# A change to a kernel

A Trainium2 kernel in raw Bass. Each change is traced through the code before it is run; then its result is given, and at the end why.

## The inputs

From the reference program:

~~~python
D_MODEL = 2048
BATCH = 1
SEQ = 256
DEPTH = 2
GRID_W = 64
CTX_LEN = 256
D_MIX = D_MODEL
SGU_WIDTH = D_MIX // 2
SGU_GROUPS = 8
SGU_GROUP_DIM = SGU_WIDTH // SGU_GROUPS
CHUNK = 128
ATTN_WIDTH = D_MIX - SGU_WIDTH
HEAD_DIM = 128
N_Q_HEADS = ATTN_WIDTH // HEAD_DIM
N_KV_HEADS = 2
KV_WIDTH = N_KV_HEADS * HEAD_DIM
Q_BLOCK = 128
ROPE_THETA = 10000.0
EPS = 1e-6
SPLIT_POINTS = (
    SGU_WIDTH,
    2 * SGU_WIDTH,
    3 * SGU_WIDTH,
    3 * SGU_WIDTH + ATTN_WIDTH,
    3 * SGU_WIDTH + ATTN_WIDTH + KV_WIDTH,
    3 * SGU_WIDTH + ATTN_WIDTH + 2 * KV_WIDTH,
)
KV_START = SPLIT_POINTS[3]
KV_END = SPLIT_POINTS[5]
D_IN = SPLIT_POINTS[5] + ATTN_WIDTH
CHUNK_2 = 64
N_EVEN = (DEPTH + 1) // 2
N_ODD = DEPTH // 2
ROPE_THETA_2 = 500000.0
NORM_EPS = 1e-5
A_HEADS = 8
A_HEAD_DIM = 128
A_ROPE_DIM = A_HEAD_DIM // 4
A_NOPE_DIM = A_HEAD_DIM - A_ROPE_DIM
A_V_DIM = 128
A_WIDTH = A_HEADS * A_V_DIM
A_Q_RANK = 512
A_KV_RANK = 256
IDX_HEADS = 16
IDX_DIM = 64
def setup_inputs(seed=0):
    out = dict(first_inputs(seed))
    for name, value in second_inputs(seed + 1).items():
        if name != "x":
            out[name + "_2"] = value
    return out
def setup_inputs(seed=0):
    import zlib
    import numpy as np
    out = dict(_drawn_inputs(seed))
    spreads = {}
    factors = {'ctx': 2.713,
     'norm_w': 3.719,
     'b_mod': 3.207,
     'b_sgu': 5.991,
     'v_norm_w': 7.041,
     'q_norm_w': 8.0,
     'k_norm_w': 8.0,
     'norm_xattn_2': 8.0,
     'norm_mem_2': 8.0,
     'final_norm_2': 23.643,
     'dsa_cq_norm_2': 3.555,
     'dsa_ckv_norm_2': 8.0,
     'dsa_kidx_norm_2': 3.547,
     'rwkv_w2_2': 3.675,
     'rwkv_a0_2': 3.6,
     'rwkv_k_k_2': 117.491,
     'rwkv_k_a_2': 17.704,
     'rwkv_ln_w_2': 25.082,
     'rwkv_ln_b_2': 28.987,
     's5_lam_re_2': 64.0,
     's5_lam_im_2': 22.176,
     's5_log_dt_2': 25.2,
     's5_b_re_2': 30.728,
     's5_b_im_2': 31.28,
     's5_c_re_2': 30.744,
     's5_c_im_2': 31.008,
     's5_b_glu_2': 200.0,
     'norm_ffn_2': 8.0,
     's5_w_glu_2': 38.224,
     'odd_w_in_2': 8.0,
     'odd_w_out_2': 8.0,
     's5_d_2': 8.0}
    for name, (base, spread) in spreads.items():
        noise = np.random.default_rng([zlib.crc32(name.encode()), seed]).standard_normal(out[name].shape)
        drawn = base * np.exp(spread * noise) if base else spread * noise
        out[name] = jnp.asarray(drawn.astype(out[name].dtype))
    for name, factor in factors.items():
        out[name] = (out[name] * factor).astype(out[name].dtype)
    return out
~~~

## The kernel

This version passes the check below. Parts that the changes do not touch are left out, as marked.

~~~python
from contextlib import ExitStack, contextmanager
from collections import defaultdict
import numpy as np
import concourse.bass as bass
from concourse import mybir
from concourse.alu_op_type import AluOpType as ALU
ACT = mybir.ActivationFunctionType
AX = mybir.AxisListType.X
F32 = mybir.dt.float32
F32R = mybir.dt.float32r
I32 = mybir.dt.int32
P = 128
D = 2048
SEQ = 256
TT = SEQ // P
# ... lines 16 to 21 left out
EVEN_COLS = 4240
A_COLS = 880
B_W, B_H, B_D = 1024, 16, 64
RC = 32
NRC = SEQ // RC
# ... lines 27 to 37 left out
class Eng:
    def __init__(self, e, sem, own):
        self.e, self.sem, self.own = e, sem, own
        self.cnt, self.seen = defaultdict(int), defaultdict(int)
# ... lines 42 to 44 left out
    def inc(self, ins, name=None):
        name = name or self.own
        ins.then_inc(self.sem(name), 1)
        self.cnt[name] += 1
        self.last = (name, self.cnt[name])
        return ins
    def sync(self):
        self.e.wait_ge(self.sem(self.last[0]), self.at(*self.last))
    def need(self, name, k=1):
        self.seen[name] += k
        self.e.wait_ge(self.sem(name), self.at(name, self.seen[name]))
    def flag(self, name):
        self.sync()
        self.e.nop().then_inc(self.sem(name), 1)
        self.cnt[name] += 1
    @contextmanager
    def loop(self, n, slopes):
        before = {k: self.cnt[k] + self.seen[k] for k in slopes}
# ... lines 63 to 69 left out
        for k, v in slopes.items():
            assert self.cnt[k] + self.seen[k] - before[k] == v, (k, v, self.cnt[k] + self.seen[k] - before[k])
            if self.cnt[k]:
                self.cnt[k] += v * (n - 1)
            else:
                self.seen[k] += v * (n - 1)
# ... lines 76 to 106 left out
def two_blocks(nc, I, out, stop=None, dbg=None, dump=()):
    ctx = ExitStack()
    with ctx:
        sems = {}
        def sem(name):
            if name not in sems:
                sems[name] = ctx.enter_context(nc.semaphore(name))
            return sems[name]
# ... lines 115 to 150 left out
        stat2 = sb("stat2", [P, 80])
# ... lines 152 to 165 left out
        a_d = dram("a_d", (NRC, B_H, RC, RC))
        t_d = dram("t_d", (NRC, B_H, RC, RC))
        kbv_d = dram("kbv_d", (SEQ, 2, 3, CH))
        o_d = dram("o_d", (SEQ, B_W))
# ... lines 170 to 175 left out
        def view(off, *shape):
            return shaped(big[:, off:off + int(np.prod(shape))], *shape)
# ... lines 178 to 295 left out
        hb = view(8192, TT, EVEN_COLS)
        ya = view(16672, TT, 1024)
        d_q = view(18720, TT, 1024)
        d_qi = view(20768, TT, 1024)
        d_qt = view(22816, 8, SEQ)
        d_qit = view(24864, 8, SEQ)
        d_v = view(26912, TT, 1024)
        d_kt = view(4096, 8, SEQ)
        d_uk = view(6144, 2, 8, HD)
        d_cqt = view(28960, 4, SEQ)
        d_ckt = view(29984, 2, SEQ)
        d_kid = view(0, TT, P)
        d_kit = view(256, 2 * SEQ)
        d_score = view(768, TT, SEQ)
        d_work = view(1280, TT, SEQ)
        d_bias = view(1792, TT, SEQ)
        d_ckw = view(2304, 256)
        d_kiw = view(2560, 64)
        d_krt = view(2624, SEQ)
        d_tmp = view(2880, 1024)
        d_top = view(3904, 8)
        def dsa_units():
            return [dict(q=d_qt[:, h, t * P:(t + 1) * P], k=d_kt[:, h, :],
                         v=[d_v[:, j, h * HD:(h + 1) * HD] for j in range(TT)],
                         out=ya[:, t, h * HD:(h + 1) * HD], gated=False, bias=d_bias[:, t, :])
                    for t in range(TT) for h in range(8)]
        R0, K0, V0, WL0, AL0, GL0 = 880, 1904, 2928, 3952, 4016, 4080
        w_sh = view(18720, TT, 3360)
        w_ar = view(18720, 8, NRC, 2, RC)
        w_bk = view(22816, 8, NRC, 2, RC)
        w_row = view(0, 5, B_W)
        w_mu = [view(6144, 2048), view(25440, 1312)]
        w_t = view(5120, 3, B_W)
        w_t4 = view(26912, B_W)
        w_lt = view(27936, 4, P)
        w_w2 = view(28448, 2, B_W)
        w_g2a = view(0, 2, B_W)
        w_tt = view(0, 64, RC)
        w_kbv = [view(2048 + 1024 * i, 2, 8, B_D) for i in range(2)]
        w_G = [view(26912, 8, 2, RC), view(5120, 8, 2, RC)]
        w_z = view(27936, CH)
        w_A = view(5120, RC, RC)
        w_T = view(6144, RC, RC)
        w_tm = view(0, RC, RC)
        w_a = view(2048, 2, 8 * RC)
# ... lines 341 to 347 stand in the diff
        s_h = [view(20480, S5_STEP, 2, PAIRS), view(8192, S5_STEP, 2, PAIRS)]
        s_u = view(16384, TT, D)
        s_C = view(16384, PAIRS, 2, 32)
        s_lam = view(28672, 12, PAIRS)
        s_l2 = view(29440, 2, 2, PAIRS)
        s_car = view(29696, 3, 2, PAIRS)
        s_ld = view(30080, P)
        s_lr = view(30208, 2, P)
        s_br = view(20480, PAIRS, 16)
        s_bi = view(21504, PAIRS, 16)
        s_be = [view(22528 + 2048 * i, PAIRS, 2, 16) for i in range(2)]
        s_cn = [view(26624 + 1024 * i, KT, 64) for i in range(2)]
        s_ce = [view(12288 + 2048 * i, KT, 2, 64) for i in range(2)]
        s_zs = pair(20480, KT, SEQ)
        s_pre = view(12288, KT, SEQ)
        s_sig = view(16384, TT, D)
        prob_turns = []
        block = ctx.enter_context(nc.Block())
        @block.sync
        def _(sp):
            q = 0
            freed, full = 0, 0
            free_at = []
            def load(g, w_cols, s, slot):
                kt = g.chunk_slots()[s]
                src = g.w[s * KS * P:(s * KS + kt) * P, :].rearrange("(q p) n -> p q n", p=P)
                n0, width = w_cols
                sp.dma_start(ring[:, slot, 1, 0:kt, 0:width], src[:, :, bass.ds(n0, width)]) \
                    .then_inc(sem(f"ring_full{slot}"), 16)
            for st in stages:
                for g in gemms[st]:
                    for c in range(g.n):
                        for s in range(g.slots):
                            for j in range(1 + len(g.riders)):
                                if s < g.slots - 1:
                                    freed += 1
                                    free_at.append(("ring_free", freed))
                                else:
                                    free_at.append(("gemm_full", full + (c + 1) * g.tiles + j))
                    full += g.n * g.tiles + len(g.riders)
                    per = g.body * g.slots
                    def plain(c):
                        nonlocal q
                        for s in range(g.slots):
# ... lines 392 to 420 left out
        def _(pool):
            L = Eng(pool, sem, "pool_step")
            def dma(dst, src, name):
                with nc.allow_non_contiguous_dma(reason="small constant"):
                    pool.dma_start(dst, src).then_inc(sem(name), 16)
            def row(src, n):
                return src.rearrange("(o n) -> o n", o=1).to_broadcast([P, n])
# ... lines 428 to 435 left out
            dma(invf[:, :], row(I["const_invf"], 24), "consts")
            dma(frame[:, :], row(I["start_frame_2"], 1), "consts")
            for l in range(2):
                dma(qk_w[:, l, 0], row(I["q_norm_w"][l], HD), "consts")
                dma(qk_w[:, l, 1], row(I["k_norm_w"][l], HD), "consts")
            dma(x4_in[:, 0:2], I["x"][0].rearrange("(t p) d -> p t d", p=P), "x_in")
            dma(x4_in[:, 2:4], I["ctx"][0].rearrange("(t p) d -> p t d", p=P), "x_in")
            for l in range(2):
# ... lines 444 to 462 left out
                dma(vnw_row, row(I["v_norm_w"][l].rearrange("g d -> (g d)"), B1_HALF), "vnw_in")
# ... lines 464 to 470 left out
                dma(gate_b, row(I["b_mod"][l, 2 * D:3 * D], D), "gate_in")
# ... lines 472 to 475 left out
            if "even" in stages:
# ... lines 477 to 480 left out
                dma(d_ckw, row(I["dsa_ckv_norm_2"][0], 256), "dsa_in")
                dma(d_kiw, row(I["dsa_kidx_norm_2"][0], 64), "dsa_in")
                L.need("uk_zero")
                for rt in range(2):
                    dma(d_uk[:, rt, :, 32:128], I["dsa_w_uk_2"][0][rt * P:(rt + 1) * P], "dsa_in")
                L.need("dqt_ready")
                dma(w_sh[1:P, 0], hb[0:P - 1, 0, A_COLS:], "shift_in0")
                L.need("kt_ready")
                dma(w_mu[0], row(I["rwkv_mu_2"][0, 0:2048], 2048), "mu_in")
                L.need("bias_ready")
                dma(w_mu[1], row(I["rwkv_mu_2"][0, 2048:3360], 1312), "mu_in")
                L.need("dsa_done")
                dma(w_sh[0:1, 1], hb[P - 1:P, 0, A_COLS:], "shift_in")
                dma(w_sh[1:P, 1], hb[0:P - 1, 1, A_COLS:], "shift_in")
                for j, name in enumerate(("w0", "a0", "k_k", "k_a")):
                    dma(w_row[:, j], row(I[f"rwkv_{name}_2"][0], B_W), "rwkv_in")
                dma(w_row[:, 4], row(I["rwkv_r_k_2"][0].rearrange("h d -> (h d)"), B_W), "rwkv_in")
                dma(w_w2[0:64, 0], I["rwkv_w2_2"][0], "rwkv_in")
                dma(w_w2[0:64, 1], I["rwkv_a2_2"][0], "rwkv_in")
                for t in range(TT):
                    L.need("arbk_ready")
                    for j, src in enumerate((hb[:, t, K0:K0 + B_W], w_t4, hb[:, t, V0:V0 + B_W])):
                        by_half = src.rearrange("p (h o d) -> p o h d", o=2, d=B_D)
                        for o in range(2):
                            dma(kbv_d[t * P:(t + 1) * P, o, j].rearrange("s (h d) -> s h d", d=B_D), by_half[:, o], "kbv_out")
                L.need("rows_done")
                dma(w_g2a[:, 0], I["rwkv_g2_2"][0, 0:P], "g2_in")
                dma(w_g2a[0:32, 1], I["rwkv_g2_2"][0, P:160], "g2_in")
                for c in range(NRC):
                    L.need("a_ready")
                    for o in range(2):
                        dma(a_d[c].rearrange("(h o) s t -> o s h t", o=2)[o],
                            w_a[64 * o:64 * o + RC, c % 2].rearrange("p (h t) -> p h t", t=RC), f"a_out{c % 2}")
                for j in range(2):
                    pool.wait_ge(sem(f"a_out{j}"), 16 * NRC)
                dma(w_A.rearrange("p s t -> p (s t)"), a_d.rearrange("c h s t -> (c h) (s t)"), "solve_in")
                L.need("solved")
                dma(t_d.rearrange("c h s t -> (c h) (s t)"), w_T.rearrange("p s t -> p (s t)"), "t_out")
                pool.wait_ge(sem("t_out"), 16)
                pool.wait_ge(sem("kbv_out"), 16 * 6 * TT)
                by_unit = t_d.rearrange("c h s t -> (c h) s t").rearrange("(u o) s t -> o s u t", o=2)
                def chunk_in(c):
                    for o in range(2):
                        for j, (r, x) in enumerate(((0, 0), (RC, 0), (0, 1))):
                            dma(w_kbv[c % 2][64 * o + r:64 * o + r + RC, x].rearrange("p h d -> p (h d)"),
                                kbv_d[c * RC:(c + 1) * RC, o, j], f"kbv_in{c % 2}")
                for o in range(2):
# ... lines 528 to 533 stand in the diff
                        dma(o_d[c * RC:(c + 1) * RC].rearrange("s (h o d) -> o s h d", o=2, d=B_D)[o],
# ... lines 535 to 546 stand in the diff
                if l == 1 and "odd" in stages:
                    L.need("lr_free")
                    for s, d in ((I["s5_lam_re_2"], s_lr[0:64, 0]), (I["s5_lam_im_2"], s_lr[0:64, 1])):
                        dma(d, s[0].rearrange("(r g) p -> r (g p)", g=2), "lam_in")
                    dma(s_ld, row(I["s5_log_dt_2"][0], P), "lam_in")
                    L.need("s5_free")
                    for s, d in ((I["s5_b_re_2"], s_br), (I["s5_b_im_2"], s_bi)):
                        dma(d, s[0].rearrange("(r g) p i -> (g p) r i", g=2), "s5_in")
                    for s, d in ((I["s5_c_re_2"], s_cn[0]), (I["s5_c_im_2"], s_cn[1])):
                        dma(d, s[0].rearrange("g i p -> (g i) p").rearrange("(k c) p -> c k p", c=P), "s5_in")
                    L.need("x_norm_odd")
                    dma(x_d.rearrange("(t p) d -> p t d", p=P), x4, "x_out")
                    pool.wait_ge(sem("x_out"), 32)
                    L.need("s5_done")
                    dma(x4, x_d.rearrange("(t p) d -> p t d", p=P), "x_back")
                if f"xat{l}" in stages:
                    L.need("mem_free")
                    dma(memb, I["mem_2"][0].rearrange("(t p) d -> p t d", p=P), "mem_in")
            if "final" in stages:
                L.need("fin_free")
                dma(view(8192, D), row(I["final_norm_2"], D), "fin_in")
                for t in range(TT):
                    L.need("y_ready")
                    dma(out[0, t * P:(t + 1) * P], xn2[:, t], "y_out")
                pool.wait_ge(sem("y_out"), 16 * TT)
        @block.tensor
        def _(pe):
            E = Eng(pe, sem, "pe_step")
            owners, given = [], defaultdict(int)
            given["act_free"] = 4
            q = 0
            tp_owners, tp_given = [], defaultdict(int)
            def begin(owner):
                g = len(owners)
                if g >= 4:
                    pe.wait_ge(sem(owners[g - 4][0]), owners[g - 4][1])
                given[owner] += 1
                owners.append((owner, given[owner]))
                return acc[g % 4]
            def mod_product(g, bank, kk, slot, k):
                at = 32 * (kk % 4)
                return pe.matmul(bank[at:at + 32, :], silu_c[:, kk, :], ring[:, slot, 1, k, :], start=(kk < 4), stop=(kk >= g.kt - 4))
            def gemm(g, lhs, hook=None):
                nonlocal q
# ... lines 591 to 735 left out
            def block1(l):
# ... lines 737 to 747 left out
                for t in range(tiles):
                    E.need("vn_ready")
                    for half in range(2):
# ... lines 751 to 755 left out
                        E.inc(mm, "unit_full")
# ... lines 757 to 766 left out
                for c in range(4):
                    for cond_ in (1, 0):
                        bank = begin("dve_free")
                        E.inc(pe.matmul(bank[:, :], sel8[:, cond_, :], gate[0:8, 0, c * CH:(c + 1) * CH], start=True, stop=True),
                              "unit_full")
                E.need("feat_ready")
                gemm(g_out, feat_lhs(feat4))
            def even():
# ... lines 775 to 779 left out
                for t in range(TT):
                    turn([hb[:, t, j * P:(j + 1) * P] for j in range(4)])
                    turn([hb[:, t, 512 + j * P:512 + (j + 1) * P] for j in range(2)])
                    turn([d_kid[:, t, :], hb[:, t, 768:800]])
# ... lines 784 to 788 left out
                for h in range(8):
# ... lines 790 to 792 left out
                    E.inc(mm, "unit_full")
# ... lines 794 to 800 left out
                for t in range(TT):
                    for hp in range(8):
                        bank = begin("act_free")
                        E.inc(pe.matmul(bank[:, :], d_qit[:, hp, t * P:(t + 1) * P], d_kit, start=True, stop=True), "unit_full")
# ... lines 805 to 808 left out
                for t in range(TT):
                    E.need("src_ready")
                    for src in (ya[:, t, :], hb[:, t, R0:R0 + B_W]):
# ... lines 812 to 815 left out
            def rwkv():
                pe.wait_ge(sem("rwkv_in"), 16 * 7)
                for t in range(TT):
                    E.need("lora_ready")
                    turn([hb[:, t, WL0:WL0 + 64], hb[:, t, AL0:AL0 + 64]])
                    E.need("lora_t")
                    for j in range(2):
                        for half in range(2):
                            bank = begin("dve_free")
                            E.inc(pe.matmul(bank[:, :], w_lt[0:64, j, :], w_w2[0:64, j, half * CH:(half + 1) * CH],
                                            start=True, stop=True), "unit_full")
                    E.need("sig_ready")
                    for half in range(2):
                        bank = begin("act_free")
                        E.inc(pe.matmul(bank[:, :], tri[:, :], w_t[:, 0, half * CH:(half + 1) * CH], start=True, stop=True),
                              "unit_full")
# ... lines 832 to 835 left out
                    E.inc(mm, "unit_full")
                    E.need("arbk_ready")
                    for a in (w_t[:, 1, :], hb[:, t, R0:R0 + B_W], w_t4, hb[:, t, K0:K0 + B_W]):
# ... lines 839 to 841 left out
                for t in range(TT):
                    turn([hb[:, t, GL0:GL0 + P], hb[:, t, GL0 + P:GL0 + 160]])
                    E.need("lora_t")
                    for half in range(2):
# ... lines 846 to 848 left out
                        E.inc(pe.matmul(bank[:, :], w_lt[0:32, 3, :], w_g2a[0:32, 1, cs], start=False, stop=True), "unit_full")
                def heads(owner, products, rows_out=RC, at=0):
                    banks = [begin(owner) for _ in range(2)]
                    for hp in range(8):
                        for o in range(2):
# ... lines 854 to 858 left out
                            if hp == 7:
                                E.inc(mm, "unit_full")
                ks = [slice(0, 64), slice(64, 128)]
                ts = [slice(0, RC), slice(64, 64 + RC)]
                two = [slice(0, 2 * RC), slice(64, 64 + 2 * RC)]
                for c in range(NRC):
# ... lines 865 to 871 left out
                for c in range(NRC):
# ... lines 873 to 878 left out
                    heads("dve_free", lambda hp, o: state(hp, o, 0) + [(w_G[c % 2][ts[o], hp, 0, :], kbv[ts[o], 1, hp, :])])
                    if c < NRC - 1:
                        within(c + 1)
                    E.need("z_ready")
                    heads("dve_free", lambda hp, o: [(w_tt[ts[o], c * 8 + hp, :], w_z[ts[o], hp * 64:hp * 64 + 64])], at=RC)
                    E.need("u_ready")
                    if c < NRC - 1:
# ... lines 886 to 904 left out
            def ffn(l):
                turn_all(lambda t: xn2[:, t, :], TT, D)
                E.need("feat_ready")
                for half in range(2):
                    g_up, g_down = gemms[f"ffn{l}"][2 * half:2 * half + 2]
                    def turn_hidden(c, i):
                        if c == 0:
                            return
                        for t in range(TT):
                            E.need("sq_ready")
                            bank = tp[len(tp_owners) % 4]
                            E.seen["raw_ready"] += 1
# ... lines 917 to 933 left out
            def odd():
# ... lines 935 to 951 left out
                for b in range(NB + 1):
                    if b < NB:
                        ts = slice(b * S5_STEP, (b + 1) * S5_STEP)
                        for k0 in range(0, KT, per_bank // 2):
                            banks = [begin("act_free") for _ in range(4)]
                            for j in range(4):
                                rows = slice(32 * j, 32 * j + 32)
                                for n in range(per_bank):
                                    k, ri = k0 + n // 2, n % 2
                                    mm = pe.matmul(banks[j][:, n * S5_STEP:(n + 1) * S5_STEP],
                                                   s_B[rows, k, ri, :], s_ut[rows, k, ts], start=True, stop=True)
                                E.inc(mm, "unit_full")
# ... lines 964 to 968 left out
                    if b:
                        E.need("scan_done")
                        for k0 in range(0, KT, per_bank):
# ... lines 972 to 978 left out
                            E.inc(mm, "unit_full")
# ... lines 980 to 999 left out
        def _(act):
# ... lines 1001 to 1009 left out
            def skip(name, k):
                nonlocal g_n
                E.seen[name] += k
# ... lines 1013 to 1072 left out
            def square_sums(src, junk, tiles, eps_col):
# ... lines 1074 to 1076 left out
                E.inc(f(stat2[:, 0:tiles], stat[:, 0:tiles], ACT.Sqrt, bias=eps[:, eps_col:eps_col + 1], scale=1.0 / D), "sd_ready")
            def root(n, n0=0):
                E.need("ms_ready")
                E.inc(f(stat2[:, n0:n], stat[:, n0:n], ACT.Sqrt), "sd_ready")
            def attend(units):
# ... lines 1082 to 1106 left out
                E.seen["pv_full"] += min(n, 2)
# ... lines 1108 to 1128 left out
            def project(item, to_mix=None):
# ... lines 1130 to 1132 left out
                if kind == "mod":
                    def keep(c, cs, t, bank):
                        if n >= 2:
                            if MODS[n - 2][1] < 8:
                                E.seen["cols_full"] = max(E.seen["cols_full"], sum(c < 8 for _, c in MODS[:n - 1]))
                                act.wait_ge(sem("cols_full"), E.seen["cols_full"])
# ... lines 1139 to 1162 left out
            def block1(l):
# ... lines 1164 to 1194 left out
                for item in b1_items[l]:
                    project(item, to_mix)
                    if item[0] == "kv":
                        root(8 * tiles)
                E.flag("proj_done")
                root(72, 32)
                skip("unit_full", 2 * g_out.tiles)
                attend(b1_units(l))
                hi_parts(tiles, D, feat4)
                skip("unit_full", 8)
                stream(g_out)
            def even():
# ... lines 1207 to 1210 left out
                def to_hb(c, cs, t, bank):
                    if c == 7 and t == 1:
                        E.need("x_out", 16)
                    E.inc(f(hb[:, t, cs], bank, ACT.Copy), "act_free")
                evac(g_in, to_hb)
                E.flag("even_h")
                root(6)
# ... lines 1218 to 1221 left out
                for h in range(8):
                    E.inc(f(d_kt[:, h, :], take("unit_full")[:, 0:SEQ], ACT.Copy), "act_free")
# ... lines 1224 to 1228 left out
                for n in range(TT * 8):
                    bank = take("unit_full")
                    if n >= 4:
                        E.need("rl_used")
                    E.inc(f(slots[n % 4], bank, ACT.Relu), "act_free")
                    E.flag("rl_ready")
                E.need("rl_used", 4)
                attend(dsa_units())
                for t in range(TT):
                    if t == 0:
                        E.need("mix_done")
                        for u in range(TT):
                            E.inc(f(hb[:, u, GL0:GL0 + 160], hb[:, u, GL0:GL0 + 160], ACT.Sigmoid))
                    E.inc(f(hb[:, t, WL0:WL0 + 64], hb[:, t, WL0:WL0 + 64], ACT.Tanh), "lora_ready")
                    skip("unit_full", 4)
                    E.need("pre_sig")
                    E.inc(f(w_t[:, 0], w_t[:, 0], ACT.Sigmoid))
                    E.inc(f(w_t4, w_t4, ACT.Sigmoid), "sig_ready")
                    root(B_H)
                    banks = [take("unit_full") for _ in range(3)]
                    E.need("einv_go")
                    for half in range(2):
                        ins = f(w_t[:, 2, half * CH:(half + 1) * CH], banks[half][:, :], ACT.Exp, scale=DECAY)
                        E.inc(ins, "einv_ready")
                    E.need("einc_go")
                    for half in range(2):
                        E.inc(f(w_t[:, 2, half * CH:(half + 1) * CH], banks[half][:, :], ACT.Exp, scale=-DECAY), "act_free")
                    E.inc(f(w_pc[:, :, t * 4:t * 4 + 4], banks[2][:, 0:32].rearrange("p (h c) -> p h c", c=4), ACT.Exp,
                            scale=-DECAY), "act_free")
                    E.inc(f(w_t[:, 0], w_t[:, 0], ACT.Exp, scale=-DECAY), "eexc_ready")
                E.need("kbv_out", 16 * 6 * TT)
                for t in range(TT):
                    for half in range(2):
                        E.inc(f(hb[:, t, K0 + half * CH:K0 + (half + 1) * CH], take("unit_full")[:, :], ACT.Copy), "act_free")
                E.flag("gate_ready")
                skip("unit_full", 2 * NRC)
                skip("unit_full", 4)
                for c in range(NRC):
                    skip("unit_full", 10 if c < NRC - 1 else 4)
                    if c >= 2:
                        E.need(f"o_out{c % 2}", 32)
                    banks = [take("unit_full") for _ in range(2)]
                    for o in range(2):
# ... lines 1272 to 1278 stand in the diff
                g_q, g_kv, g_o = gemms[f"xat{l}"]
                E.need("x_ready")
                square_sums(lambda t: x4[:, t], lambda t: xn2[:, t], TT, 1)
                hi_parts(TT, D, feat)
                evac(g_q, lambda c, cs, t, bank: E.inc(f(xa_q[:, t], bank, ACT.Copy), "act_free"))
                E.need("mem_in", 16)
                square_sums(lambda t: memb[:, t], lambda t: xn2[:, t], TT, 1)
                hi_parts(TT, D, feat)
                evac(g_kv, lambda c, cs, t, bank: E.inc(f(xa_kv[:, t, c * CH:(c + 1) * CH], bank, ACT.Copy), "act_free"))
                E.flag("xqk_ready")
                attend(xat_units())
                hi_parts(TT, 512, xa_ot)
                stream(g_o)
            def ffn(l):
                E.need("x_ready")
                square_sums(lambda t: x4[:, t], lambda t: xn2[:, t], TT, 1)
                hi_parts(TT, D, feat)
                def relu2(c, cs, t, bank):
                    dst = HID[c % 2][:, t]
                    E.inc(f(dst, bank, ACT.Relu), "act_free")
                    E.sync()
                    E.inc(f(dst, dst, ACT.Square), "sq_ready")
                for half in range(2):
                    g_up, g_down = gemms[f"ffn{l}"][2 * half:2 * half + 2]
                    evac(g_up, relu2, counts=("sq_ready", "raw_ready", "hi_ready"))
                    hi_parts(TT, CH, lambda t, k, n: hidden(g_up.n - 1, 0, 0, t))
                    stream(g_down)
            def odd():
                g_in, g_glu, g_out = gemms["odd"]
                E.need("x_ready")
                square_sums(lambda t: x4[:, t], lambda t: xn2[:, t], TT, 1)
                hi_parts(TT, D, feat)
                E.need("s5_ang")
                E.inc(f(s_lam[:, 2], s_lam[:, 2], ACT.Exp), "s5_dt")
                E.need("s5_ang")
                E.inc(f(s_lam[:, 3], s_lam[:, 3], ACT.Exp))
                E.inc(f(s_lam[:, 5], s_lam[:, 5], ACT.Sin))
                E.inc(f(s_lam[:, 6], s_lam[:, 6], ACT.Sin), "s5_trig")
                evac(g_in, copy_to(s_u))
                E.flag("s_u_ready")
                NB = SEQ // S5_STEP
                per_bank = CH // S5_STEP
                for b in range(NB + 1):
                    if b < NB:
                        if b == 1:
                            E.need("c_ready")
                        for k0 in range(0, KT, per_bank // 2):
                            for j in range(4):
                                bank = take("unit_full")
# ... lines 1328 to 1330 left out
                    if b:
                        ts = slice((b - 1) * S5_STEP, b * S5_STEP)
                        for h, k0 in enumerate(range(0, KT, per_bank)):
                            skip("unit_full", 1)
                            E.need("y_ready_s5")
                            E.inc(f(s_ut[:, k0:k0 + per_bank, ts], stage[:, h].rearrange("p (k t) -> p k t", t=S5_STEP),
# ... lines 1337 to 1367 left out
        def _(dve):
# ... lines 1369 to 1375 left out
            def skip(name, k):
                nonlocal g_n
                E.seen[name] += k
# ... lines 1379 to 1384 left out
            def tt(out, a, b, op, name=None):
                return E.inc(dve.tensor_tensor(out, a, b, op), name)
            def ts(out, a, s1, s2, op0, op1=None, name=None):
                ins = dve.tensor_scalar(out, a, s1, s2, op0, op1) if op1 is not None else dve.tensor_scalar(out, a, s1, s2, op0)
                return E.inc(ins, name)
# ... lines 1390 to 1397 left out
            def norm(src, dst, tiles, name="src_ready"):
                E.need("sd_ready")
                E.inc(dve.reciprocal(stat2[:, 0:tiles], stat2[:, 0:tiles]))
                E.sync()
                for t in range(tiles):
                    ts(dst(t), src(t), stat2[:, t:t + 1], None, ALU.mult, name=name)
# ... lines 1404 to 1484 left out
            def attend(units):
                nonlocal g_n, t_n
                n = len(units)
                for i in range(n + 2):
                    if i < n:
                        u, s = units[i], i % 2
                        nk = u["k"].shape[-1]
                        if u["bias"] is None:
# ... lines 1493 to 1497 left out
                            ts(att_s[:, s:s + 1], att_s[:, 4 + s:5 + s], -HD ** -0.5, None, ALU.mult, name="nmax_ready")
                        else:
# ... lines 1500 to 1504 left out
                            ts(att_s[:, s:s + 1], att_s[:, 4 + s:5 + s], -1.0, None, ALU.mult, name="nmax_ready")
                    if 0 <= i - 1 < n:
                        E.need("tp_full")
                        t_n += 1
                        E.inc(dve.reciprocal(att_s[:, 8 + (i - 1) % 4:9 + (i - 1) % 4], att_s[:, 2 + (i - 1) % 2:3 + (i - 1) % 2]))
                    if i >= 2:
# ... lines 1511 to 1515 left out
                        else:
                            ts(u["out"], bank[:, 0:HD], att_s[:, r:r + 1], None, ALU.mult, name="dve_free")
                E.sync()
            def wrap(ang, r, rc):
# ... lines 1520 to 1522 left out
                ts(rc, ang, 1.0 / TWO_PI, magic, ALU.mult, ALU.add)
                E.sync()
                ts(rc, rc, -magic, None, ALU.add)
# ... lines 1526 to 1531 left out
                ts(rc, r, TWO_PI / 4, TWO_PI / 2, ALU.add, ALU.is_gt)
                E.sync()
                ts(rc, rc, -TWO_PI, TWO_PI / 4, ALU.mult, ALU.add)
# ... lines 1535 to 1537 left out
                for v in (r, rc):
                    ts(v, v, top, -top, ALU.min, ALU.max)
            if "load" in stages:
# ... lines 1541 to 1551 left out
                for t in range(TT):
                    ts(angle[:, 2, 24 * t:24 * t + 24], invf[:, :], stat[:, t:t + 1], None, ALU.mult)
# ... lines 1554 to 1557 left out
            def project(item, hook=None):
# ... lines 1559 to 1567 left out
                if kind == "mod":
                    if n < 8:
                        stream(mods[n])
                    else:
                        E.seen["gemm_full"] += 1
# ... lines 1573 to 1592 left out
            def block1(l):
# ... lines 1594 to 1598 left out
                def gate_u(c, i):
# ... lines 1600 to 1603 left out
                    if c == 5:
# ... lines 1605 to 1608 left out
                        ts(stat[:, 0:8 * tiles], stat[:, 0:8 * tiles], 1.0 / HD, 1e-6, ALU.mult, ALU.add, "ms_ready")
                        E.flag("stage_free")
                def norm_v():
                    E.need("sd_ready")
                    E.inc(dve.reciprocal(stat2[:, 0:8 * tiles], stat2[:, 0:8 * tiles]))
                    E.sync()
                    for t in range(tiles):
                        v = blocks(vb[:, t], HD)
                        tt(v, v, along(stat2[:, t * 8:t * 8 + 8], HD), ALU.mult)
# ... lines 1618 to 1642 left out
                for t in range(tiles):
                    for half in range(2):
                        bank = take("unit_full")
# ... lines 1646 to 1653 left out
                ts(stat[:, 32:72], stat[:, 32:72], 1.0 / HD, 1e-6, ALU.mult, ALU.add, "ms_ready")
                E.need("sd_ready")
                E.inc(dve.reciprocal(stat2[:, 32:72], stat2[:, 32:72]))
                E.sync()
                for t in range(4):
                    k = blocks(kvb[:, t, 0:256], HD)
                    parts = [(k, 2, stat2[:, 64 + t * 2:66 + t * 2], 1)]
                    if t < tiles:
                        parts.append((blocks(qb[:, t], HD), 8, stat2[:, 32 + t * 8:40 + t * 8], 0))
# ... lines 1663 to 1697 left out
                for c in range(4):
                    for cond_ in (1, 0):
                        cs = slice(c * CH, (c + 1) * CH)
                        tt(gate[:, cond_, cs], take("unit_full")[:, :], gate_b[:, cs], ALU.add, "dve_free")
# ... lines 1702 to 1721 left out
            def even():
# ... lines 1723 to 1732 left out
                for t in range(TT):
                    for j, (c0, cw) in enumerate(((0, 512), (512, 256), (800, 64))):
                        v = hb[:, t, c0:c0 + cw]
# ... lines 1736 to 1740 left out
                        ts(s, s, 1.0 / cw, 1e-5, ALU.mult, ALU.add)
                E.flag("ms_ready")
                E.need("sd_ready")
                E.inc(dve.reciprocal(stat2[:, 0:6], stat2[:, 0:6]))
# ... lines 1745 to 1747 left out
                for t in range(TT):
                    for j, (c0, cw) in enumerate(((0, 512), (512, 256), (800, 64))):
                        v = hb[:, t, c0:c0 + cw]
                        dst = v if j < 2 else d_kid[:, t, 0:64]
                        ts(dst, v, stat2[:, 3 * t + j:3 * t + j + 1], None, ALU.mult)
# ... lines 1753 to 1755 left out
                    ts(hb[:, t, 864:880], hb[:, t, 864:880], 0.25 * 0.125, None, ALU.mult)
                    E.sync()
                    rotate(hb[:, t, 768:784].unsqueeze(1), hb[:, t, 784:800].unsqueeze(1),
# ... lines 1759 to 1775 left out
                skip("unit_full", 8)
# ... lines 1777 to 1789 left out
                for t in range(TT):
                    score = d_score[:, t]
                    for hp in range(8):
                        E.need("rl_ready")
                        r = slots[(t * 8 + hp) % 4]
                        for o in range(2):
                            h = 2 * hp + o
                            w = hb[:, t, 864 + h:865 + h]
                            name = "rl_used" if o else "dve_step"
                            if h == 0:
                                ts(score, r[:, 0:SEQ], w, None, ALU.mult)
# ... lines 1801 to 1815 left out
                    ts(d_bias[:, t], work, TAKEN, None, ALU.is_equal)
                    E.sync()
                    ts(d_bias[:, t], d_bias[:, t], -1.0, 1e30, ALU.add, ALU.mult)
                skip("unit_full", 16)
# ... lines 1820 to 1826 left out
            def rwkv():
# ... lines 1828 to 1831 left out
                for t in range(TT):
                    if t:
                        E.need("shift_in", 32)
                    parts = [(hb[:, t, A_COLS + c0:A_COLS + c0 + cw], w_sh[:, t, c0:c0 + cw], mu)
# ... lines 1836 to 1847 left out
                for t in range(TT):
                    T0, T1, T2, T4 = w_t[:, 0], w_t[:, 1], w_t[:, 2], w_t4
                    r, k, v = (hb[:, t, o:o + B_W] for o in (R0, K0, V0))
# ... lines 1851 to 1856 left out
                    for dst, b in ((T0, w0), (T4, a0)):
                        for half in range(2):
                            cs = slice(half * CH, (half + 1) * CH)
                            tt(dst[:, cs], take("unit_full")[:, :], b[:, cs], ALU.add, "dve_free")
# ... lines 1861 to 1863 left out
                    means(stat[:, 0:B_H], T1, B_H, B_D, T2)
                    E.sync()
                    ts(stat[:, 0:B_H], stat[:, 0:B_H], 1e-24, None, ALU.max, name="ms_ready")
                    E.need("sd_ready")
                    E.inc(dve.reciprocal(stat2[:, 0:B_H], stat2[:, 0:B_H]))
                    E.sync()
                    tt(blocks(T1, B_D), blocks(T1, B_D), along(stat2[:, 0:B_H], B_D), ALU.mult)
# ... lines 1871 to 1878 left out
                    E.inc(dve.tensor_reduce(w_bon[:, t], blocks(T2, B_D), AX, ALU.add))
                    tt(T4, T4, T1, ALU.mult)
                    E.flag("einv_go")
                    banks = [take("unit_full") for _ in range(3)]
# ... lines 1883 to 1898 left out
                for t in range(TT):
# ... lines 1900 to 1903 left out
                    skip("unit_full", 2)
                E.need("gate_ready")
                strict, upto = (lambda o, n: over(mask32[64 * o:64 * o + RC, 0:RC], n)), (lambda o, n: over(mask32[64 * o:64 * o + RC, RC:], n))
                for c in range(NRC):
                    if c >= 2:
                        E.need(f"a_out{c % 2}", 32)
                    for o in range(2):
                        rs = slice(64 * o, 64 * o + RC)
                        bank = take("unit_full")
# ... lines 1913 to 1916 left out
                E.inc(dve.memset(flat_t, 0.0))
                E.sync()
                E.inc(dve.memset(flat_t[:, 0:RC * RC:RC + 1], 1.0))
                E.sync()
                for i in range(1, RC):
                    tt(w_tm[:, 0:i, 0:i], w_T[:, 0:i, 0:i], over(w_A[:, 0:i, i], i), ALU.mult)
                    E.sync()
                    E.inc(dve.tensor_reduce(w_T[:, 0:i, i], w_tm[:, 0:i, 0:i], AX, ALU.add, negate=True))
                    E.sync()
                E.flag("solved")
                rs = [slice(64 * o, 64 * o + RC) for o in range(2)]
                us = [slice(64 * o + RC, 64 * o + 2 * RC) for o in range(2)]
                def within(c):
                    G = w_G[c % 2]
                    for o in range(2):
                        bank = take("unit_full")[rs[o], :].rearrange("p (h a t) -> p h a t", a=2, t=RC)
                        for a, m in ((0, strict), (1, upto)):
                            tt(G[rs[o], :, a, :], bank[:, :, a, :], m(o, 8), ALU.mult, "dve_free" if a else None)
                    for o in range(2):
                        bank = take("unit_full")[us[o], 0:8 * RC]
                        tt(G[us[o], :, 1, :], blocks(bank, RC), over(mask32[us[o], RC:], 8), ALU.mult, "dve_free")
                    E.flag("G_ready")
                within(0)
                for c in range(NRC):
                    for o in range(2):
                        E.inc(dve.tensor_copy(w_z[rs[o]], take("unit_full")[rs[o], :]), "dve_free")
                    E.flag("z_ready")
                    if c < NRC - 1:
                        within(c + 1)
                    for o in range(2):
                        ts(w_kbv[c % 2][us[o], 1].rearrange("p h d -> p (h d)"), take("unit_full")[us[o], :], -1.0, None,
                           ALU.mult, name="dve_free")
                    E.flag("u_ready")
                    if c < NRC - 1:
                        new = w_st[(c + 1) % 2]
                        for o in range(2):
                            ks = slice(64 * o, 64 * o + 64)
                            old, dst = (w[ks].rearrange("p h d -> p (h d)") for w in (w_st[c % 2], new))
                            bank = take("unit_full")[ks, :]
                            if c == 0:
                                E.inc(dve.tensor_copy(dst, bank), "dve_free")
                            else:
                                tt(dst, old, bank, ALU.add, "dve_free")
                        E.sync()
# ... lines 1961 to 1968 stand in the diff
                    E.sync()
                    ts(m, m, 1.0 / B_D, None, ALU.mult)
                    E.sync()
                    tt(blocks(o, B_D), blocks(o, B_D), along(m, B_D), ALU.subtract)
# ... lines 1973 to 1992 stand in the diff
                    tt(o, o, g, ALU.mult, "src_ready")
                    E.sync()
                E.flag("rwkv_done")
            def xat(l):
                g_q, g_kv, g_o = gemms[f"xat{l}"]
                E.flag("mem_free")
                norm(lambda t: x4[:, t], lambda t: xn2[:, t], TT)
                turn_split(feat, TT, D, lambda t: col(f"norm_xattn{l}"))
                stream(g_q)
                norm(lambda t: memb[:, t], lambda t: memb[:, t], TT)
                turn_split(feat, TT, D, lambda t: col(f"norm_mem{l}"))
                stream(g_kv)
                for t in range(TT):
                    for dst in (xa_qt, xa_kt):
                        E.inc(dve.tensor_copy(dst[:, :, t * P:(t + 1) * P],
                                              turned()[:, :].rearrange("p (k t) -> p k t", t=P)), "tp_free")
                E.flag("qkt_ready")
                attend(xat_units())
                for t in range(TT):
                    E.inc(dve.nop(), "src_ready")
                turn_split(xa_ot, TT, 512)
                residual(g_o)
            def ffn(l):
                if l == 0:
                    E.flag("lr_free")
                norm(lambda t: x4[:, t], lambda t: xn2[:, t], TT)
                turn_split(feat, TT, D, lambda t: col(f"norm_ffn{l}"))
                for half in range(2):
                    g_up, g_down = gemms[f"ffn{l}"][2 * half:2 * half + 2]
                    def hidden(c, i):
                        at = 4 * (c - 1)
                        if c == 0:
                            return
                        if not isinstance(i, int):
                            at = i * (4 * g_up.body) + at
                        parts = [hid_t.at_reg(at, 4, slice(t * P, (t + 1) * P)) for t in range(TT)]
                        for d in parts:
                            bank = turned()[:, :].rearrange("p (k t) -> p k t", t=P)
                            E.inc(dve.tensor_copy(d.raw, bank), "raw_ready")
                        for d in parts:
                            take_rest(d)
                    stream(g_up, hidden, ("tp_full", "raw_ready", "hi_ready", "dve_step"))
                    hidden(g_up.n, 0)
                    E.flag("feat_ready")
                    residual(g_down, done=half == 1)
            def odd():
# ... lines 2039 to 2052 left out
                ts(lam(0), lam(0), -1e-4, None, ALU.min)
# ... lines 2054 to 2067 left out
                ts(lam(9), lam(7), -1.0, None, ALU.add)
                E.sync()
                E.inc(dve.reciprocal(lam(10), lam(10)))
# ... lines 2071 to 2083 left out
                ts(s_l2[:, 1, 1], lam(8), -1.0, None, ALU.mult)
# ... lines 2085 to 2096 left out
                for ri in range(2):
                    for g in range(2):
                        ts(s_ce[ri][:, :, g, :], s_cn[ri], gmask[:, g:g + 1], -1.0 if ri else 1.0, ALU.mult, ALU.mult)
# ... lines 2100 to 2132 left out
                for b in range(NB + 1):
                    if b < NB:
                        skip("unit_full", 2 * KT * S5_STEP * 4 // CH)
# ... lines 2136 to 2140 left out
                    if b:
                        ts_ = slice((b - 1) * S5_STEP, b * S5_STEP)
                        for h, k0 in enumerate(range(0, KT, per_bank)):
# ... lines 2144 to 2149 left out
                            bank = take("unit_full")[:, :].rearrange("p (k t) -> p k t", t=S5_STEP)
# ... lines 2151 to 2240 left out
~~~

## The check

Each version is built for the chip and then run in the instruction-level simulator with its race detector on. The run must end, and the outputs must be finite and agree with the reference within bounds. A version can fail by a data race, a semaphore race, a deadlock, NaN or inf, wrong values, a read of memory that it has not written, or a refusal by the build. The simulator fills memory that was never written with NaN and refuses most reads of bytes that still belong to an earlier tile. The race detector takes semaphore waits and drains, with what follows from them, as order. Queue order serves between TensorE's matmuls and transposes, except in the row-tile case below; on another engine it does not order a compute instruction's write after an earlier compute instruction's read, whatever the distance. It also counts as data races, when nothing orders them, two engines on one PSUM bank and 32-partition quadrant, reads included; two matmuls from different row tiles of one tiling mode into one bank and quadrant; and two Pool instructions in which different Q7 cores both read or both write the same 16 partitions, the cores being counted from each operand's start partition. A wait on an engine's compute instruction covers its earlier compute instructions. Most reads of SBUF or PSUM bytes last written under another tensor's name are refused, padding included.

## Change 1, to the kernel above

~~~diff
--- before.py
+++ after.py
@@ -341,7 +341,7 @@
         w_st = [view(7168 + 512 * i, 8, B_D) for i in range(2)]
         w_pc = sb("w_pc", [P, 8, NRC])
         w_bon = sb("w_bon", [P, TT, B_H])
-        w_ln = view(0, 2, B_W)
+        w_ln = [view(4096, B_W), view(6144, B_W)]
         w_o = stage
         s_B = view(0, KT, 2, P)
         s_ut = view(4096, KT, SEQ)
@@ -528,6 +528,8 @@
                     dma(w_tt[64 * o:64 * o + RC], by_unit[o], "t_in")
                 chunk_in(0)
                 chunk_in(1)
+                dma(w_ln[0], row(I["rwkv_ln_w_2"][0], B_W), "ln_in")
+                dma(w_ln[1], row(I["rwkv_ln_b_2"][0], B_W), "ln_in")
                 for c in range(NRC):
                     L.need("o_ready")
                     for o in range(2):
@@ -535,12 +537,11 @@
                             w_o[64 * o:64 * o + RC, c % 2].rearrange("p (h d) -> p h d", d=B_D), f"o_out{c % 2}")
                     if c + 2 < NRC:
                         chunk_in(c + 2)
-                for j in range(2):
-                    pool.wait_ge(sem(f"o_out{j}"), 16 * NRC)
-                for t in range(TT):
-                    dma(hb[:, t, R0:R0 + B_W], o_d[t * P:(t + 1) * P], "o_in")
-                dma(w_ln[:, 0], row(I["rwkv_ln_w_2"][0], B_W), "o_in")
-                dma(w_ln[:, 1], row(I["rwkv_ln_b_2"][0], B_W), "o_in")
+                    if c == NRC // 2 or c == NRC - 1:
+                        t = c // (NRC - 1)
+                        for j in range(2):
+                            pool.wait_ge(sem(f"o_out{j}"), 16 * (c + (c + j + 1) % 2) if t == 0 else 16 * NRC)
+                        dma(hb[:, t, R0:R0 + B_W], o_d[t * P:(t + 1) * P], f"o_in{t}")
                 L.need("rwkv_done")
                 dma(x4, x_d.rearrange("(t p) d -> p t d", p=P), "x_back")
             for l in range(2):
@@ -1272,7 +1273,8 @@
                         ts = slice(64 * o, 64 * o + RC)
                         E.inc(f(w_o[ts, c % 2], banks[o][ts, :], ACT.Copy), "act_free")
                     E.flag("o_ready")
-                root(2 * B_H)
+                for t in range(TT):
+                    root((t + 1) * B_H, t * B_H)
                 hi_parts(TT, D, feat_e)
                 stream(g_out)
             def xat(l):
@@ -1961,8 +1963,10 @@
                         tt(new, new, along(w_pc[:, :, c], B_D), ALU.mult)
                         E.flag("st_ready")
                     skip("unit_full", 2)
-                E.need("o_in", 64)
-                for t in range(TT):
+                dve.wait_ge(sem("unit_full"), E.seen["unit_full"])
+                E.need("ln_in", 32)
+                for t in range(TT):
+                    E.need(f"o_in{t}", 16)
                     o = hb[:, t, R0:R0 + B_W]
                     m = stat[:, t * B_H:(t + 1) * B_H]
                     E.inc(dve.tensor_reduce(m, blocks(o, B_D), AX, ALU.add))
@@ -1973,20 +1977,18 @@
                     E.sync()
                     means(m, o, B_H, B_D, w_t[:, 0])
                     E.sync()
-                    ts(m, m, 1.0 / B_D, 64e-5, ALU.mult, ALU.add)
-                    E.sync()
-                E.flag("ms_ready")
-                E.need("sd_ready")
-                E.inc(dve.reciprocal(stat2[:, 0:2 * B_H], stat2[:, 0:2 * B_H]))
-                E.sync()
-                for t in range(TT):
-                    o, g, v = (hb[:, t, x:x + B_W] for x in (R0, K0, V0))
+                    ts(m, m, 1.0 / B_D, 64e-5, ALU.mult, ALU.add, name="ms_ready")
+                    g, v = (hb[:, t, x:x + B_W] for x in (K0, V0))
                     tt(blocks(w_t[:, 0], B_D), blocks(v, B_D), along(w_bon[:, t], B_D), ALU.mult)
+                    E.need("sd_ready")
+                    sd = stat2[:, t * B_H:(t + 1) * B_H]
+                    E.inc(dve.reciprocal(sd, sd))
+                    E.sync()
                     tt(blocks(o, B_D), blocks(o, B_D), along(stat2[:, t * B_H:(t + 1) * B_H], B_D), ALU.mult)
                     E.sync()
-                    tt(o, o, w_ln[:, 0], ALU.mult)
-                    E.sync()
-                    tt(o, o, w_ln[:, 1], ALU.add)
+                    tt(o, o, w_ln[0], ALU.mult)
+                    E.sync()
+                    tt(o, o, w_ln[1], ALU.add)
                     E.sync()
                     tt(o, o, w_t[:, 0], ALU.add)
                     E.sync()
~~~

### Trace

1. The diff, hunk by hunk.
 - `w_ln` changes from one view at 0 to two views, `view(4096, B_W)` and `view(6144, B_W)`.
 - Pool: two loads into `w_ln` on the new semaphore `ln_in`, after the first two `chunk_in` calls.
 - Pool: the `o_d` read-back moves into the chunk loop, at c == 4 and c == 7, with waits on `o_out0` and `o_out1` and new semaphores `o_in0` and `o_in1`.
 - ACT: `root(2 * B_H)` becomes two roots, over columns 0:16 and 16:32.
 - DVE: `o_in` >= 64 is replaced by a `unit_full` wait, `ln_in` 32 and `o_in{t}` 16.
 - DVE: the two tail loops are fused, with `ms_ready` and `sd_ready` once per t.

2. Do the `w_ln` views sit on live bytes? In columns, `w_tt` is 0..2048, the two `w_kbv` are 2048..4096, and `w_G[1]` is 8*2*32 = 512 wide at 5120..5632. `w_A` is 5120..6144, `w_T` is 6144..7168, and `w_st` is 7168..8192. `w_ln[0]` is 4096..5120, whose earlier holder is `w_row[:, 4]`. Pool passed `L.need("rows_done")` and `L.need("solved")` long before; the `rows_done` flag itself is in left-out lines, but `solved` is flagged by DVE after its work on those rows. `w_ln[1]` is 6144..7168, the old `w_T`. Its last reader is the `t_out` DMA, and `pool.wait_ge(sem("t_out"), 16)` stands before the loads. Both places are free.

3. Is `ln_in` counted correctly? Two DMAs of 16 make 32, and DVE waits for 32, the full total. Each load covers 128 partitions by 1024, the shape that `tt(o, o, w_ln[0], ALU.mult)` reads. This is sound.

4. DVE scratch `w_t[:, 0]` is `view(5120, ...)`, columns 5120..6144, and overlaps `w_G[1]`. PE reads `w_G[1]` in chunk 7. The removed `E.need("o_in", 64)` formerly ordered this through ACT and Pool. The new line is `dve.wait_ge(sem("unit_full"), E.seen["unit_full"])`. In chunk 7 DVE takes 2 for z and 2 for u, then `skip("unit_full", 2)` counts the two output banks. ACT counts the same: skip 4, take 2. The wait therefore covers the last output matmuls, and with them the reads of `w_G[1]`. It closes.

5. Is the destination of the early read-back free at c == 4? `hb[:, 0, R0:R0 + B_W]` was read by PE transposes and by DVE in the preparation. Those precede the chunk products, which reach ACT through `unit_full` and Pool through `o_ready`. ACT's gate copies go to K0, not R0. Pool holds five `o_ready` counts by then. The overwrite is ordered.

6. Which chunks does the t = 0 read need? Rows 0..127 with RC = 32 are chunks 0, 1, 2 and 3. Chunk 4 writes rows 128..159, which are disjoint. Each chunk issues two DMAs (o = 0, 1), each adding 16 to `o_out{c % 2}`, so 32 per chunk.

7. The `o_out` values by hand.
 - c = 0: `o_out0` is to reach 32.
 - c = 1: `o_out1` is to reach 32.
 - c = 2: `o_out0` 64.
 - c = 3: `o_out1` 64.
 - c = 4: `o_out0` 96 when both new DMAs have landed.
 The Pool wait at c = 4, t = 4 // 7 = 0, is `16 * (c + (c + j + 1) % 2)`. For j = 1 this is 16 * (4 + 6 % 2) = 64, exactly the total issued on `o_out1`. For j = 0 it is 16 * (4 + 5 % 2) = 80.

8. Is 80 a defined point on `o_out0`? Before chunk 4's store, ACT ran `E.need(f"o_out{c % 2}", 32)` for c = 2 and c = 4, so it waited for 64 before writing `w_o[.., 0]` and flagging `o_ready`. So 64 stands when Pool issues chunk 4's two stores. Both stores are then in flight on the same semaphore, taking it from 64 to 96. The value 80 lies halfway: either the o = 0 store or the o = 1 store can supply it, or a mixture of their engine increments. "DMA: Bandwidth & Descriptors" in the Trainium skill says that DMAs in flight sharing a semaphore can satisfy an intermediate count before one given DMA has landed, and that two DMAs through the same engine or queue are not ordered in completion. No wait stands between the two stores. This is a wait that different increments can meet.

9. Does it also corrupt data? Chunks 0 and 2 had landed by the ACT wait of 64, passed on by `o_ready`. Chunks 1 and 3 are covered by the full 64 on `o_out1`. The bytes that the t = 0 read-back takes are therefore ordered whichever store of chunk 4 lands first. No data race and no wrong value follows; the fault is in the semaphore alone.

10. Correction check on the neighbours: are such partial waits elsewhere in the printed code? `kbv_out` is waited at 16 * 6 * TT, `t_out` at 16, `shift_in` at 32 and `a_out{j}` at 16 * NRC, all full totals of what is issued. ACT's `o_out` waits are multiples of 32, before the next pair on that parity is issued. The 80 is the only printed wait that falls inside a pair in flight.

11. At c = 7, t = 7 // 7 = 1 and both waits are 16 * 8 = 128. Each parity has four chunks of 32, which is 128. The `o_d` rows 128..255 are complete. `o_in0` and `o_in1` each receive one DMA and are waited at 16.

12. Can Pool or ACT get stuck? At c = 4 Pool has already run `chunk_in(6)`, and the waited stores are already issued; nothing they need depends on a later Pool instruction. ACT's roots follow its chunk loop, and DVE's `ms_ready` for t = 0 needs only `o_in0`, `ln_in` and `unit_full`. DVE gives two `ms_ready` and takes two `sd_ready`, against ACT's two roots. There is no cycle.

13. The fused tail. `means(m, o, B_H, B_D, w_t[:, 0])` is followed by `E.sync()`, so the bonus product may overwrite the scratch. `ts(... name="ms_ready")` is the last write of `m`, and ACT reads it after the increment. The reciprocal follows `sd_ready` and works on `stat2` columns t*16..t*16+16, written by `root((t + 1) * B_H, t * B_H)`. The `E.sync()` after it also covers the bonus product before `tt(o, o, w_t[:, 0], ALU.add)`. The sync ending the loop body orders t = 1's scratch write after t = 0's last read. All operands are SBUF tensors on DVE or ACT.

14. Weighing. Memory placement, data order and counts hold everywhere traced. The remaining fault is the `o_out0` >= 80 wait, met by either of two unordered stores each adding 16. It arises on every build of the program, so a detector of semaphore races should report it at chunk 4. The uncertainty is whether the detector counts two stores from one issuing queue as unordered increments. The forecast is a semaphore race.

Verdict before the run: it fails with a semaphore race (chance of passing: 25 in 100).

### Result

The version failed with a semaphore race.

~~~text
SemaphoreRace: Pool (I-3204) waits for semaphore $156 o_out0 >= 80, which can be met by Pool (I-3195) (incremented it to 80) and also by Pool (I-3196) (incremented it to 96): on hardware the wait may pass after either.
~~~

## Trying a fix

Step 8 found it: I-3195 and I-3196 are chunk 4's two unordered stores, taking `o_out0` from 64 through 80 to 96. The added parity term lacks its factor of two stores. Doubling it gives 96, the full total, and keeps 64 on `o_out1`. No other printed wait repeats this.

~~~diff
--- before.py
+++ after.py
@@ -541,5 +541,5 @@
                         t = c // (NRC - 1)
                         for j in range(2):
-                            pool.wait_ge(sem(f"o_out{j}"), 16 * (c + (c + j + 1) % 2) if t == 0 else 16 * NRC)
+                            pool.wait_ge(sem(f"o_out{j}"), 16 * (c + 2 * ((c + j + 1) % 2)) if t == 0 else 16 * NRC)
                         dma(hb[:, t, R0:R0 + B_W], o_d[t * P:(t + 1) * P], f"o_in{t}")
                 L.need("rwkv_done")
~~~

At c = 4 the waits become 96 on `o_out0` and 64 on `o_out1`, each the total issued so far, so no subset of stores can meet them. Chunk 6's later stores come after the wait. Both awaited stores are already issued, so no deadlock follows. The risk left is a fault the first one hid, in the moved `w_ln` views or the fused tail beside left-out lines; the printed orderings there hold, so a pass is likely. Chance of passing: 86 in 100.

The patched version passed the check.

The pass confirms that totals of 96 and 64 at chunk 4 remove the race and that the check finds no second fault; the patched version was not run on a chip. The patch cures the ambiguous wait but adds more order than the read needs: Pool now waits for both of chunk 4's stores, giving up their overlap with the early read-back. By the rule for counted waits, `16 * c`, 64 on each semaphore, would also do: chunk 4's increments of `o_out0` come after ACT's wait for 64, and 64 is the total issued on `o_out1`. That form was not run.

## Why change 1 failed

A wait for a count is safe against an increment that it did not count if that increment is ordered after the wait, or after the increments that it counted. Here the second sixteen is ordered after neither. The Trainium skill's page on DMA supports this: DMAs in flight on one semaphore can fill an intermediate count. Before the change, Pool waited only for `16 * NRC` after the loop, with nothing more in flight.

On a chip the early read would still take landed rows: chunks 0 to 3 are covered by ACT's wait before `o_ready` and by the j = 1 wait. This is read from the code, not run.

The trace in hindsight. Steps 7 and 8 decided it, with the value and the two stores found before the run, and step 9 rightly kept the data apart from the semaphore. The result settles the doubt in step 14: two stores issued by Pool count as increments that can each meet the wait. The pass also bears out, for the checker, the closures in steps 2, 4, 11, 12 and 13, since the patched version keeps the `w_ln` views, the `unit_full` wait and the fused tail. Step 2 leaned on the left-out flagging of `rows_done`, and step 5 on left-out PE and DVE lines for the earlier readers of R0.

To carry over. When a full-total wait on a DMA semaphore is moved into the loop that issues the DMAs, compute its threshold for that trip and compare it with all increments issued so far. If the value falls inside a group of DMAs in flight, so that an increment it does not count is ordered neither after the wait nor after the increments it counts, it is a semaphore race to the checker even when the bytes read have already landed. A lower value is safe when every uncounted increment has one of those orders.
